# A change to a kernel

A Trainium2 kernel in raw Bass. Each change is traced through the code before it is run; then its result is given, and at the end why.

## The inputs

From the reference program:

~~~python
D_MODEL = 1024
BATCH = 1
SEQ = 256
DEPTH = 2
D_A = D_MODEL // 2
HEAD_A = 64
N_HEADS_A = D_A // HEAD_A
LORA_DECAY = 64
LORA_ICLR = 64
LORA_GATE = 128
N_DIR = 2
C_RWKV = 3 * D_A + N_DIR * LORA_DECAY + N_DIR * LORA_ICLR + LORA_GATE
RWKV_SPLITS = [D_A, 2 * D_A, 3 * D_A, 3 * D_A + N_DIR * LORA_DECAY,
               3 * D_A + N_DIR * LORA_DECAY + N_DIR * LORA_ICLR]
DECAY_SCALE = math.exp(-0.5)
GN_EPS = 64e-5
HEAD_B = 64
D_B = D_MODEL // 2
N_HEADS_B = D_B // (2 * HEAD_B)
C_ATTN = 3 * D_B
ALIBI_MAX_EXP = 8.0
Q_BLOCK = 128
N_BRANCH = 2
C_IN = C_RWKV + C_ATTN + N_BRANCH * D_MODEL
D_FF = ((8 * D_MODEL // 3 + 127) // 128) * 128
NORM_EPS = 1e-6
GRID_W = 64
CTX_LEN = 256
N_EVEN = (DEPTH + 1) // 2
N_ODD = DEPTH // 2
HEAD_DIM = 64
ATTN_HEADS = 8
KV_HEADS = 2
GQA_GROUP = ATTN_HEADS // KV_HEADS
WINDOW = 128
ATTN_BLOCK = 128
ROPE_BASE = 10000.0
GMLP_GROUPS = 8
GMLP_DIM = 64
CHUNK = 128
Q_W = ATTN_HEADS * HEAD_DIM
KV_W = KV_HEADS * HEAD_DIM
def setup_inputs(seed=0):
    out = dict(first_inputs(seed))
    for name, value in second_inputs(seed + 1).items():
        if name != "x":
            out[name + "_2"] = value
    return out
def setup_inputs(seed=0):
    import zlib
    import numpy as np
    out = dict(_drawn_inputs(seed))
    spreads = {}
    factors = {'norm_ffn1': 3.026,
     'k_k': 5.515,
     'ln_x_g': 5.241,
     'ln_x_b': 4.5,
     'q_gain': 4.32,
     'k_gain': 4.563,
     'subln_g': 3.882,
     'norm_ffn2': 3.954,
     'ctx_2': 3.808,
     'norm1_g_2': 6.81,
     'norm2_g_2': 35.608,
     'attn_sink_2': 8.0,
     'gmlp_b_s_2': 32.531,
     'pool_scale_2': 30.259}
    for name, (base, spread) in spreads.items():
        noise = np.random.default_rng([zlib.crc32(name.encode()), seed]).standard_normal(out[name].shape)
        drawn = base * np.exp(spread * noise) if base else spread * noise
        out[name] = __import__('jax').numpy.asarray(drawn.astype(out[name].dtype))
    for name, factor in factors.items():
        out[name] = (out[name] * factor).astype(out[name].dtype)
    return out
~~~

## The kernel

This version passes the check below. Parts that the changes do not touch are left out, as marked.

~~~python
import math
from contextlib import ExitStack
import numpy as np
import concourse.bass as bass
from concourse import mybir
F32 = mybir.dt.float32
F32R = mybir.dt.float32r
U32 = mybir.dt.uint32
ALU = mybir.AluOpType
ACT = mybir.ActivationFunctionType
AX = mybir.AxisListType
P = 128
D = 1024
SEQ = 256
NT = SEQ // P
KC = D // P
DEPTH = 2
BANK = 512
DA = D // 2
HA = 64
NHA = DA // HA
LORA = 64
C_RWKV = 3 * DA + 3 * P
C_ATTN = 3 * DA
C_IN = C_RWKV + C_ATTN + 2 * D
D_FF = ((8 * D // 3 + 127) // 128) * 128
NF = D_FF // P
# ... lines 28 to 30 left out
CH = 64
# ... lines 32 to 37 left out
PH, NK, TOPK = 8, 128, 16
# ... lines 39 to 42 left out
HEADS = NT * PH
TILE = KC * BANK
PIECES = 4
WPROJ = 384
def constant_table():
    parts = {}
# ... lines 49 to 56 left out
    before = [row < col, row > col]
# ... lines 58 to 72 left out
    place, at, flat = {}, 0, []
# ... lines 74 to 77 left out
        place[name] = (at, n, shape)
# ... lines 79 to 92 left out
        lo, hi = np.clip(t - w // 2, 0, SEQ), np.clip(t + w // 2, 0, SEQ)
# ... lines 94 to 97 left out
    def __init__(self, nc, eng, vector):
        self.nc, self.eng, self.on_vector = nc, eng, vector
# ... lines 100 to 102 left out
    def tt(self, out, a, b, op, free=False):
        self._order(free)
        return self.nc.vector.tensor_tensor(out, a, b, op)
    def mul(self, out, a, b, free=False):
        return self.tt(out, a, b, ALU.mult, free)
    def add(self, out, a, b, free=False):
        return self.tt(out, a, b, ALU.add, free)
    def sub(self, out, a, b, free=False):
        return self.tt(out, a, b, ALU.subtract, free)
    def ts(self, out, a, s1, op0, s2=None, op1=None, free=False):
        self._order(free)
        if op1 is None:
            return self.nc.vector.tensor_scalar(out, a, s1, None, op0)
        return self.nc.vector.tensor_scalar(out, a, s1, s2, op0, op1)
    def stt(self, out, a, s, b, op0, op1, free=False):
        self._order(free)
        return self.nc.vector.scalar_tensor_tensor(out=out, in0=a, scalar=s, in1=b, op0=op0, op1=op1)
    def dot(self, out, a, b, total, free=False):
# ... lines 121 to 123 left out
    def sum(self, out, a, free=False):
        self._order(free)
        return self.nc.vector.reduce_sum(out, a, AX.X)
    def max(self, out, a, free=False):
        self._order(free)
        return self.nc.vector.reduce_max(out, a, AX.X)
    def copy(self, out, a, free=False):
        self._order(free)
        if self.on_vector:
            return self.nc.vector.tensor_copy(out, a)
        return self.nc.scalar.copy(out, a)
    def recip(self, out, a, free=False):
        self._order(free)
        return self.nc.vector.reciprocal(out, a)
    def fn(self, out, a, func, scale=1.0, bias=0.0, total=None, free=False):
        self._order(free)
        kw = {} if total is None else {"accum_out": total}
        return self.nc.scalar.activation(out, a, func, bias=bias, scale=scale, **kw)
class Semaphores:
    def __init__(self, nc, ctx, names):
        self.sets = [{name: ctx.enter_context(nc.semaphore(f"{name}_{half}")) for name in names} for half in range(2)]
        self.now = 0
# ... lines 146 to 151 left out
class Kernel:
    def __init__(self, nc, ctx, sems):
        self.nc, self.ctx = nc, ctx
        self.sem, self.names = Semaphores(nc, ctx, sems), 0
        self.rows = [ctx.enter_context(nc.semaphore(f"row{r}")) for r in range(RING)]
        self.row_uses = [0] * RING
        self.arrived = [ctx.enter_context(nc.semaphore(f"arrived{u}")) for u in range(6)]
        self.fills = [0] * 6
        self.preloaded = False
        self.table, self.place = constant_table()
        self.table_dram = nc.inline_tensor(self.table, name="shape_constants").ap()
        self.C = self.sb("constants", [P, self.table.shape[1]])
        self.X = self.sb("residual", [P, NT, D])
        self.cond = self.sb("conditions", [P, 2 * KC])
        self.gains = self.sb("gain_columns", [P, DEPTH * 3 * KC])
        self.squares = self.sb("square_sums", [P, NT, 2])
        self.junk = self.sb("squares_out", [P, BANK])
        self.raw = self.sb("raw_weights", [P, 2, TILE])
        self.ps = ctx.enter_context(nc.psum_tensor("banks", [P, 8, BANK], F32))
    def sb(self, name, shape, dt=F32, ctx=None):
        self.names += 1
        return (ctx or self.ctx).enter_context(self.nc.sbuf_tensor(f"{name}_{self.names}", shape, dt))
# ... lines 174 to 187 left out
    def clear(self):
        self.nc.gpsimd.sem_clear(self.sem.span())
        self.sem.now = 1 - self.sem.now
# ... lines 191 to 196 left out
def load_stage(k, pairs, ahead=None):
# ... lines 198 to 209 left out
    turned, copied_v, copied_s = k.sem["turned"], k.sem["copied_v"], k.sem["copied_s"]
    ident = k.const("ident")
# ... lines 212 to 243 left out
def norm_stage(k, x, gain, out, scale_row=None, shift_row=None, ahead=None, turned_to=None, extra=()):
# ... lines 245 to 249 left out
        g = k.sb("gain", [P, D], ctx=c)
        junk = k.sb("junk", [P, D], ctx=c)
        ss = k.sb("square_sums", [P, NT], ctx=c)
        rs = k.sb("root", [P, NT], ctx=c)
# ... lines 254 to 272 left out
                        act.wait_ge(k.sem["turned"], n + 1)
                        o.copy(group(turned_to.hi, n), k.bank(n, 4, P), free=True).then_inc(k.sem["copied_s"], 1)
# ... lines 275 to 279 left out
                        pe.wait_ge(k.sem["stored"], n // 2 + 1)
# ... lines 281 to 284 left out
                        last.then_inc(k.sem["turned"], 1)
# ... lines 286 to 300 left out
                    last.then_inc(k.sem["stored"], 1)
                if turned_to is not None:
                    for n in range(2 * NT):
                        dve.wait_ge(k.sem["copied_s"], n + 1)
# ... lines 305 to 316 left out
class Split:
    def __init__(self, hi, lo):
        self.hi, self.lo = hi, lo
    def __getitem__(self, at):
        return Split(self.hi[at], self.lo[at])
    def rearrange(self, *a, **kw):
        return Split(self.hi.rearrange(*a, **kw), self.lo.rearrange(*a, **kw))
def split_sb(k, name, shape, ctx):
    return Split(k.sb(name + "_hi", shape, F32R, ctx), k.sb(name + "_lo", shape, F32R, ctx))
def keep_warm(k, bank, n):
    for _ in range(n):
        k.nc.tensor.matmul(k.bank(bank), k.const("ident"), k.C[:, 0:BANK], start=True, stop=True)
def multiply(nc, out, lhs, rhs, start, stop):
    nc.tensor.matmul(out, lhs.hi, rhs.hi, start=start, stop=False)
    nc.tensor.matmul(out, lhs.hi, rhs.lo, start=False, stop=False)
    return nc.tensor.matmul(out, lhs.lo, rhs.hi, start=False, stop=stop)
def turn_split_stage(k, jobs):
    nc = k.nc
    turned, high, low = k.sem["turned"], k.sem["copied_s"], k.sem["copied_v"]
# ... lines 336 to 342 left out
                    last = nc.tensor.transpose(k.bank(n % 8)[:, c * P:c * P + P], src, k.const("ident"))
                last.then_inc(turned, 1)
        @block.scalar
        def _(act):
            for n, (sources, dst) in enumerate(jobs):
                act.wait_ge(turned, n + 1)
                nc.scalar.copy(dst.hi, k.bank(n % 8, len(sources), P)).then_inc(high, 1)
# ... lines 350 to 356 left out
class Weights:
    def __init__(self, tiles, pieces, depth=2, start=0):
        self.tiles, self.pieces, self.depth, self.start = tiles, pieces, depth, start
    def place(self, t, u):
        return ((u if self.depth == 2 else t) + self.start) % self.depth
    def sem(self, t, u):
        return self.place(t, u) + (0 if self.depth == 2 else 2)
    def raw(self, k, t, u):
        room = k.raw[:, :, :].rearrange("p a n -> p (a n)")
        n = 2 * TILE // self.depth
        return room[:, self.place(t, u) * n:(self.place(t, u) + 1) * n]
    def load(self, k, sp, t, u):
        for at, shape, src in self.pieces(t):
# ... lines 370 to 373 left out
            sp.dma_start(dst, src).then_inc(k.arrived[self.sem(t, u)], 16)
    def per_tile(self):
        return 16 * len(self.pieces(0))
# ... lines 377 to 379 left out
    def ready(self, before):
        return sorted((max([t for t in range(before.tiles) if set(before.quarters(t)) & set(self.quarters(n))], default=-1), n)
                      for n in range(min(self.depth, self.tiles)))
    def each(self, eng, lo, hi, body):
        if self.depth == 2:
            steps(eng, lo, hi, body)
        else:
            for t in range(lo, hi):
                body(t, t % 2, t // 2)
# ... lines 389 to 398 stand in the diff
    return Weights(kc // step, lambda t: [(0, (step, D), view[:, bass.ds(t * step, step), :])], 4, start)
def half_weights(w, lo, hi):
    view = w.rearrange("(k p) n -> p k n", p=P)
    half = KC // 2
# ... lines 403 to 407 left out
    k.preloaded = True
class SideSums:
# ... lines 410 to 413 left out
    def __init__(self, k, tiles, sums, ctx_sums, which, room):
        self.k, self.tiles, self.sums, self.ctx_sums, self.which = k, tiles, sums, ctx_sums, which
        self.w, self.acc = room
    def load(self, sp, i):
        if i < len(self.which):
            sp.dma_start(self.w[:, i % 2, :], self.tiles[self.which[i]]).then_inc(self.k.sem[f"side_in{i % 2}"], 16)
# ... lines 420 to 433 left out
    def end(self, sp):
        for i in range(max(0, len(self.which) - 4), len(self.which), 2):
            sp.wait_ge(self.k.sem[f"side_out{i // 2 % 2}"], self.stores(i))
    def make(self, o, i):
# ... lines 438 to 443 left out
        for kc_ in range(self.HALF):
            o.eng.drain()
            w = self.w[:, i % 2, kc_ * BANK:(kc_ + 1) * BANK]
            for who in range(2 if n // 2 in self.BOTH else 1):
                at = who * KC + n % 2 * self.HALF + kc_
                acc, c = self.acc[:, u, who], k.cond[:, at:at + 1]
                if n % 2 == 0 and kc_ == 0:
                    last = o.ts(acc, w, c, ALU.mult, free=True)
                else:
# ... lines 453 to 491 stand in the diff
            act.wait_ge(changed, b + 1)
        o.fn(k.junk[:, :], k.X[:, b // 2, b % 2 * BANK:(b % 2 + 1) * BANK], ACT.Square,
             total=k.squares[:, b // 2, b % 2:b % 2 + 1])
def stream(k, block, wts, ahead, size, parts, done, done_per, finish_steps, act_steps=None, side=None, head=None, act_end=None):
    nc = k.nc
    high, low = k.sem["high"], k.sem["low"]
    tiles, per = wts.tiles, wts.per_tile()
    base = [f * 1 for f in k.fills]
# ... lines 500 to 502 left out
    def pieces(t):
        if isinstance(t, int) and t == 0:
            return [slice(n * size // PIECES, (n + 1) * size // PIECES) for n in range(PIECES)]
        return [slice(0, size)]
    @block.sync
    def _(sp):
        for t in range(first, min(depth, tiles)):
            wts.load(k, sp, t, t % 2)
        for last, n in early:
            if last < 0:
                ahead.load(k, sp, n, n % 2)
        def load(t, u, m):
            sp.wait_ge(low, t + (PIECES - depth))
            wts.load(k, sp, t, u)
        if side is None:
# ... lines 518 to 525 stand in the diff
                if t > depth:
                    side.step(sp, t - depth - 1)
        for last, n in early:
            if last >= 0:
                sp.wait_ge(low, last + PIECES)
# ... lines 531 to 534 left out
    def _(act):
        def part(t, u, m):
            sem = wts.sem(t, u)
            raw = wts.raw(k, t, u)
            act.wait_ge(k.arrived[sem], (m if depth == 2 else t // depth) * per + (base[sem] + per))
            if not (isinstance(t, int) and t < 2):
# ... lines 541 to 556 stand in the diff
        if act_steps is not None:
            act_steps(act, o, tiles - 1, (tiles - 1) % 2)
        if act_end is not None:
            act_end(act, o)
    @block.vector
    def _(dve):
        o = Ops(nc, dve, True)
        def part(t, u, m):
            raw = wts.raw(k, t, u)
            for n, cs in enumerate(pieces(t)):
# ... lines 567 to 577 stand in the diff
        if side is None:
            wts.each(dve, 1, tiles, both)
        else:
            for t in range(1, tiles):
# ... lines 582 to 584 left out
    for t in range(tiles):
        k.fills[wts.sem(t, t % 2)] += per
    k.preloaded = ahead is not None
def wait_split(k, pe, t, part, n_parts):
    if isinstance(t, int) and t == 0:
        if part * PIECES % n_parts == 0:
            pe.wait_ge(k.sem["low"], part * PIECES // n_parts + 1)
    elif part == 0:
        pe.wait_ge(k.sem["low"], t + PIECES)
def slot(parts, u, **dims):
    names = " ".join(dims)
    return parts[:, u, :].rearrange(f"p ({names}) -> p {names}", **dims)
def linear_stage(k, lhs, wts, width, finish, ahead=None, groups=NT, head=None):
    nc = k.nc
    summed, drained = k.sem["summed"], k.sem["drained"]
    size = KC * width
    with ExitStack() as c, nc.Block() as block:
        parts = split_sb(k, "weight_parts", [P, 2, size], c)
        @block.tensor
        def _(pe):
            def tile(t, u, m):
                w = slot(parts, u, k=KC, n=width)
# ... lines 607 to 621 stand in the diff
        def finish_steps(dve, o, t, u):
            for j in range(groups):
                dve.wait_ge(summed, t * groups + (j + 1))
                finish(o, t, j, k.bank(u * groups + j)[:, 0:width]).then_inc(drained, 1)
        stream(k, block, wts, ahead, size, parts, summed, groups, finish_steps, head=head)
    k.clear()
def linear_sum_stage(k, lhsT, kc, wts, finish, ahead=None, side=None, squares=False):
    nc = k.nc
    used = k.sem["used"]
    step = kc // wts.tiles
    with ExitStack() as c, nc.Block() as block:
        parts = split_sb(k, "weight_parts", [P, 2, step * D], c)
        @block.tensor
        def _(pe):
            for t in range(wts.tiles):
                w = slot(parts, t % 2, k=step, n=D)
                for b in range(2 * NT):
                    j, half = b // 2, b % 2
                    for s in range(step):
                        if j == 0 and (t == 0 or b + s == 0):
                            wait_split(k, pe, t, 2 * s + half, 2 * step)
# ... lines 643 to 645 left out
                    if t == wts.tiles - 1:
                        last.then_inc(k.sem["summed"], 1)
                if t < wts.tiles - 1:
                    last.then_inc(used, 1)
        def finish_steps(dve, o, t, u):
            if isinstance(t, int) and t == wts.tiles - 1:
                for b in range(2 * NT):
                    dve.wait_ge(k.sem["summed"], b + 1)
                    last = finish(o, b // 2, b % 2, k.bank(b))
                    if squares:
                        last.then_inc(k.sem["stored"], 1)
# ... lines 657 to 722 stand in the diff
    size = KC // 2 * BANK
    cw = C_RWKV // 4
    l0 = 3 * DA
    r, kx = p[:, :, 0:DA], p[:, :, DA:2 * DA]
    base = [f * 1 for f in k.fills]
    order = (3, 0, 1, 2)
    with ExitStack() as c:
        wl = k.sb("lora_w", [P, 3, DA], ctx=c)
        bias = k.sb("lora_bias", [P, 2, 2, DA], ctx=c)
        per = k.sb("per_channel", [P, 3, DA], ctx=c)
        low = k.sb("low", [P, NT, 3 * P], ctx=c)
        lowT = k.sb("lowT", [P, 3, SEQ], ctx=c)
        nrm = k.sb("norms", [P, NT, NHA], ctx=c)
        parts = split_sb(k, "weight_parts", [P, 2, size], c)
# ... lines 737 to 796 left out
                        last = nc.tensor.transpose(k.bank(4 + j)[:, n * P:(n + 1) * P], low[:, j, n * P:(n + 1) * P], k.const("ident"))
# ... lines 798 to 830 left out
                def squash(dst, first):
                    for n in range(4):
                        act.wait_ge(S["biased"], first + n + 1)
                        o.fn(dst[:, n // 2, n % 2, :], dst[:, n // 2, n % 2, :], ACT.Sigmoid, free=True).then_inc(S["squashed"], 1)
# ... lines 835 to 943 left out
        k.preloaded = False
# ... lines 945 to 956 left out
        gate = kx
# ... lines 958 to 977 left out
    def __init__(self, names):
        self.names = names
# ... lines 980 to 988 left out
class QkNorm:
    HEADS = 2 * NHA
    def __init__(self, k, qk, bonus, v, gate, lamc, rows_, columns, ln, out, c):
        self.k, self.qk, self.bonus, self.v, self.gate, self.lamc = k, qk, bonus, v, gate, lamc
# ... lines 993 to 998 left out
        self.cols = k.sb("qk_gains", [P, 2], ctx=c)
        self.ss = k.sb("qk_squares", [P, NT, self.HEADS], ctx=c)
        self.junk = k.sb("qk_squares_out", [P, HA], ctx=c)
        self.loaded = 16 * 8
    def load(self, sp):
        S = self.k.sem
        gain, bias, vectors, sub = self.rows
# ... lines 1006 to 1009 left out
        for dst, src in loads:
# ... lines 1011 to 1015 left out
        S = self.k.sem
# ... lines 1017 to 1025 left out
        act.wait_ge(self.k.sem["drained"], 1)
# ... lines 1027 to 1030 left out
        S = self.k.sem
# ... lines 1032 to 1050 left out
        j, part = (level - 1) // 2, (level - 1) % 2
# ... lines 1052 to 1066 left out
    cols = [slice(h * HA, h * HA + HA) for h in range(NHA)]
    chunks = [slice(ch * CH, ch * CH + CH) for ch in range(2)]
# ... lines 1069 to 1095 left out
            def _(sp):
                norm.load(sp)
# ... lines 1098 to 1310 left out
def finish_mixers(k, proj, y, qT, move, fresh, gained, rest, lam, gain_col, sub_gain, out, ahead):
    nc = k.nc
    C = k.const
    S = k.sem
# ... lines 1315 to 1320 left out
    with ExitStack() as c:
# ... lines 1322 to 1334 left out
        with nc.Block() as block:
            @block.sync
            def _(sp):
                sp.dma_start(alibi[:, :, :, :], table).then_inc(S["loaded"], 16)
                preload(k, sp, ahead)
                sp.wait_ge(S["loaded"], 16)
# ... lines 1341 to 1379 left out
                        nc.tensor.matmul(spot(n)[:, mm, :], C("ident"), alibi[:, j, h, :], start=True, stop=False)
# ... lines 1381 to 1481 left out
            def _(dve):
# ... lines 1483 to 1522 left out
                for n in range(N + 2):
# ... lines 1524 to 1530 left out
                    if n == N:
                        dve.wait_ge(S["y_rooted"], 1)
                        o.recip(var[:, :, :], var[:, :, :], free=True)
                        o.mul(mean[:, :, :], mean[:, :, :], var[:, :, :]).then_inc(S["y_shifted"], 1)
# ... lines 1535 to 1542 left out
                o.ts(ss[:, :, :], ss[:, :, :], 1.0 / P, ALU.mult, EPS, ALU.add, free=True).then_inc(S["reduced"], 1)
# ... lines 1544 to 1546 left out
                heads = lambda j: out[:, j, :].rearrange("p (h n) -> p h n", h=NHB)
                for j in range(NT):
                    o.mul(heads(j), heads(j), spread(ss[:, j, :], P), free=j > 0)
                for j in range(NT):
# ... lines 1551 to 1558 stand in the diff
    mat = lambda name: a[name][l]
    w_proj = row_weights(mat("w_in"), C_RWKV // WPROJ, WPROJ, start=1)
# ... lines 1561 to 1568 stand in the diff
        flat = lambda name: a[name].rearrange("l h n -> l (h n)")[bass.ds(l, 1), :]
        lamc = k.sb("lambda_constants", [P, 2], ctx=c)
        gates = proj[:, :, C_RWKV + C_ATTN:]
# ... lines 1572 to 1579 left out
        for br in range(2):
            def gated(o, j, half, bank, br=br):
# ... lines 1582 to 1587 left out
        mT = split_sb(k, "mergedT", [P, KC, SEQ], c)
        turn_tokens(k, gates[:, :, 0:D], mT, KC)
        def residual(o, j, half, bank):
# ... lines 1591 to 1597 stand in the diff
    room = k.raw[:, :, :].rearrange("p a n -> p (a n)")
    block_of = lambda rows_, n: rows_[:, n * BANK:(n + 1) * BANK]
    jobs = ([(block_of(room, n), block_of(cm, n)) for n in range(4)]
# ... lines 1601 to 1611 left out
    def load(sp, dst, l, which, sem):
        for blk, half, n, many in which:
            sp.dma_start(dst[:, blk * BANK:(blk + many) * BANK],
                         a["mod_sums"][half][:, n * BANK:(n + many) * BANK]).then_inc(sem, 16)
# ... lines 1616 to 1638 left out
                nc.tensor.matmul(k.bank(n), ones[:, :], src, start=True, stop=True).then_inc(S["summed"], 1)
# ... lines 1640 to 1654 left out
    def __init__(self, k, mod, ones, bias):
        self.k, self.ones = k, ones
        self.rows_ = [mod[:, (4 + n) * BANK:(5 + n) * BANK] for n in range(8)]
        self.bias = [bias[:, n * BANK:(n + 1) * BANK] for n in range(8)]
# ... lines 1659 to 1664 left out
                pe.wait_ge(k.sem["copied_v"], n - 3)
# ... lines 1666 to 1669 left out
                               stop=True).then_inc(k.sem["summed"], 1)
# ... lines 1671 to 1673 left out
            act.wait_ge(k.sem["summed"], n + 1)
            o.copy(self.rows_[n], k.bank((4 + n) % 8), free=True).then_inc(k.sem["drained"], 1)
def norm_pair_stage(k, jobs, gain, extra, ahead, beside):
    nc = k.nc
    S = k.sem
    group = lambda to, n: to[:, n % 2 * 4:n % 2 * 4 + 4, n // 2 * P:n // 2 * P + P]
    halves = [(i, j) for i in range(2) for j in range(NT)]
    with ExitStack() as c:
        raw_gain = k.sb("gain", [P, D], ctx=c)
        g = k.sb("scaled_gains", [P, 2, D], ctx=c)
        junk = k.sb("junk", [P, D], ctx=c)
        ss = k.sb("square_sums", [P, 2 * NT], ctx=c)
        rs = k.sb("root", [P, 2 * NT], ctx=c)
# ... lines 1687 to 1717 left out
                        last = nc.tensor.transpose(k.bank(n)[:, i * P:(i + 1) * P], out[:, n % 4 // 2, at:at + P], k.const("ident"))
# ... lines 1719 to 1751 left out
    both = np.stack([np.stack([cos, cos], 2), np.stack([-sin, sin], 2)], 1).astype(np.float32)
# ... lines 1753 to 1771 left out
    S = k.sem
# ... lines 1773 to 1804 left out
                        nc.tensor.matmul(k.bank((n + e) % 4)[:, 0:SEQ], C("ident"), room.window[:, j, :],
                                         start=False, stop=True).then_inc(S["summed"], 1)
# ... lines 1807 to 2006 left out
    def __init__(self, room, w):
        self.room, self.view = room, w.rearrange("(k p) n -> p k n", p=P)
    def load(self, k, sp, which):
        for t in which:
            sp.dma_start(self.room[:, t, :].rearrange("p (k n) -> p k n", k=KC),
                         self.view[:, :, t * 256:(t + 1) * 256]).then_inc(k.arrived[0 if which is self.FIRST else 1], 16)
# ... lines 2013 to 2066 left out
    def step(self, o, n, part):
        return (self.keys, self.pairs, self.places, self.finish)[part](o, n)
class Norm:
    def __init__(self, k, rs, h, i, j, gain, shift=None, added=None):
        self.k, self.rs, self.i, self.j, self.gain, self.shift = k, rs[:, j:j + 1], i, j, gain, shift
        self.h, self.added = h, added
# ... lines 2073 to 2080 left out
    def act_root(self, act, o):
        act.wait_ge(self.k.sem["reduced"], self.i + 1)
        o.fn(self.rs, self.rs, ACT.Sqrt, free=True).then_inc(self.k.sem["rooted"], 1)
# ... lines 2084 to 2098 left out
    def dve(self, dve, o):
        self.dve_sums(dve, o)
        self.dve_scale(dve, o)
class OutHead:
    NORMS = 0
# ... lines 2104 to 2142 left out
    def act(self, act, o):
        self.copies(act, o.copy, 0, self.k.sem["shifted"])
# ... lines 2145 to 2159 left out
class PoolHead:
    NORMS = 1
# ... lines 2162 to 2340 left out
def peer(k, a, l, mods, ones, h, room, wts=None, out=None):
# ... lines 2342 to 2348 left out
    with ExitStack() as c:
# ... lines 2350 to 2433 left out
                def gate(n):
                    dve.wait_ge(S["gate_exped"], n + 1)
                    o.recip(tot[:, n:n + 1], tot[:, n:n + 1])
                    o.ts(best[:, n], best[:, n], tot[:, n:n + 1], ALU.mult).then_inc(S["gates_ready"], 1)
# ... lines 2438 to 2537 left out
        if wts is not None:
            for t in range(wts.tiles):
                k.fills[wts.sem(t, t % 2)] += wts.per_tile()
# ... lines 2541 to 2546 left out
SEMAPHORES = (["loaded", "turned", "copied_v", "copied_s", "squared", "rooted", "reduced", "summed", "drained",
               "used", "pre_done", "biased", "squashed", "shifted", "delta", "lows_mixed", "lows_made", "lows_turned", "lows_copied", "lora_made",
               "kk_summed", "kd_made", "exped", "masked", "prod", "got",
               "grown", "done", "stored", "dotted", "gates_ready", "written", "chosen", "gate_exped", "side_in0", "side_in1",
# ... lines 2551 to 2557 stand in the diff
        w_first = [pair_weights(a["ffn1_in"][l], D_FF, l) for l in range(DEPTH)]
        load_stage(k, [(k.C[:, :], k.table_dram), (k.cond[:, :], a["cond_columns"]), (k.gains[:, :], a["gain_columns"]), (k.X[:, :, :], a["x"][0].rearrange("(j p) d -> p j d", p=P))], w_first[0])
        with ExitStack() as c:
# ... lines 2561 to 2569 left out
                def _(act):
                    o = Ops(nc, act, False)
                    square_pieces(k, act, o, None)
                    o.fn(k.cond[:, :], k.cond[:, :], ACT.Silu)
# ... lines 2574 to 2612 left out
~~~

## The check

Each version is built for the chip and then run in the instruction-level simulator with its race detector on. The run must end, and the outputs must be finite and agree with the reference within bounds. A version can fail by a data race, a semaphore race, a deadlock, NaN or inf, wrong values, a read of memory that it has not written, or a refusal by the build. The simulator fills memory that was never written with NaN and refuses most reads of bytes that still belong to an earlier tile. The race detector takes semaphore waits and drains, with what follows from them, as order. Queue order serves between TensorE's matmuls and transposes, except in the row-tile case below; on another engine it does not order a compute instruction's write after an earlier compute instruction's read, whatever the distance. It also counts as data races, when nothing orders them, two engines on one PSUM bank and 32-partition quadrant, reads included; two matmuls from different row tiles of one tiling mode into one bank and quadrant; and two Pool instructions in which different Q7 cores both read or both write the same 16 partitions, the cores being counted from each operand's start partition. A wait on an engine's compute instruction covers its earlier compute instructions. Most reads of SBUF or PSUM bytes last written under another tensor's name are refused, padding included.

## Change 1, to the kernel above

~~~diff
--- before.py
+++ after.py
@@ -389,10 +389,19 @@
 def row_weights(w, tiles, width, kc=KC, **places):
     view = w.rearrange("(k p) n -> p k n", p=P)
     return Weights(tiles, lambda t: [(0, (kc, width), view[:, :, bass.ds(t * width, width)])], **places)
+class PairWeights(Weights):
+    def __init__(self, w, cols, start=0):
+        super().__init__(cols // 256, None, start=start)
+        self.view, self.cols = w.rearrange("(k p) n -> p k n", p=P), cols
+    def load(self, k, sp, t, u):
+        dst = self.raw(k, t, u).rearrange("p (k h n) -> p k h n", k=KC, h=2)
+        for h in range(2):
+            sp.dma_start(dst[:, :, h, :], self.view[:, :, bass.ds(t * 256 + h * self.cols, 256)]).then_inc(
+                k.arrived[self.sem(t, u)], 16)
+    def per_tile(self):
+        return 32
 def pair_weights(w, cols, start=0):
-    view = w.rearrange("(k p) n -> p k n", p=P)
-    return Weights(cols // 256, lambda t: [(h * KC * 256, (KC, 256), view[:, :, bass.ds(t * 256 + h * cols, 256)])
-                                           for h in range(2)], start=start)
+    return PairWeights(w, cols, start)
 def sum_weights(w, kc, start=0):
     view = w.rearrange("(k p) n -> p k n", p=P)
     step = 2
@@ -453,39 +462,55 @@
                     last = o.stt(acc, w, c, acc, ALU.mult, ALU.add, free=True)
         last.then_inc(k.sem["side_done"], 1)
 class NormHead:
+    PAIRS = KC // PIECES
     def __init__(self, k, gain, hT, xn, rs):
         self.k, self.gain, self.hT, self.xn, self.rs = k, gain, hT, xn, rs
-    def act_root(self, act, o):
+    def bank(self, j, c):
+        return self.k.bank(4 + 2 * j + c // 4)[:, c % 4 * P:(c % 4 + 1) * P]
+    def act(self, act, o, cast_piece):
         act.wait_ge(self.k.sem["reduced"], 1)
         o.fn(self.rs[:, :], self.rs[:, :], ACT.Sqrt).then_inc(self.k.sem["rooted"], 1)
-    def dve_scale(self, dve, o):
+        for n in range(PIECES):
+            cast_piece(n)
+            self.act_copies(act, o, 0, range(n * self.PAIRS, (n + 1) * self.PAIRS))
+        self.act_copies(act, o, 1, range(KC))
+    def act_copies(self, act, o, j, which):
+        k = self.k
+        for c in which:
+            act.wait_ge(k.sem["turned"], j * KC + c + 1)
+            o.fn(self.hT.hi[:, c, j * P:(j + 1) * P], self.bank(j, c), ACT.Copy, scale=self.gain(c),
+                 free=True).then_inc(k.sem["copied_s"], 1)
+    def dve(self, dve, o, low_piece):
         k, rs = self.k, self.rs
         o.add(rs[:, :], k.squares[:, :, 0], k.squares[:, :, 1])
         o.ts(rs[:, :], rs[:, :], 1.0 / D, ALU.mult, EPS, ALU.add).then_inc(k.sem["reduced"], 1)
         dve.wait_ge(k.sem["rooted"], 1)
         o.recip(rs[:, :], rs[:, :])
-        for j in range(NT):
-            o.ts(self.xn[:, j, :], k.X[:, j, :], rs[:, j:j + 1], ALU.mult, free=j > 0).then_inc(k.sem["stored"], 1)
-    def turn(self, pe):
+        self.dve_scale(o, 0, False)
+        for n in range(PIECES):
+            low_piece(n)
+            self.dve_lows(dve, o, 0, range(n * self.PAIRS, (n + 1) * self.PAIRS))
+            if n == 0:
+                self.dve_scale(o, 1, True)
+        self.dve_lows(dve, o, 1, range(KC))
+    def dve_scale(self, o, j, free):
+        o.ts(self.xn[:, j, :], self.k.X[:, j, :], self.rs[:, j:j + 1], ALU.mult, free=free).then_inc(self.k.sem["stored"], 1)
+    def dve_lows(self, dve, o, j, which):
         k = self.k
-        keep_warm(k, 0, 4)
-        for j in range(NT):
-            pe.wait_ge(k.sem["stored"], j + 1)
-            for c in range(KC):
-                last = k.nc.tensor.transpose(k.bank(c)[:, j * P:(j + 1) * P], self.xn[:, j, c * P:(c + 1) * P], k.const("ident"))
-                if j == NT - 1:
-                    last.then_inc(k.sem["turned"], 1)
-    def act_copies(self, act, o):
+        for c in which:
+            dve.wait_ge(k.sem["copied_s"], j * KC + c + 1)
+            o.stt(self.hT.lo[:, c, j * P:(j + 1) * P], self.bank(j, c), self.gain(c),
+                  self.hT.hi[:, c, j * P:(j + 1) * P].bitcast(F32), ALU.mult, ALU.subtract, free=True).then_inc(k.sem["copied_v"], 1)
+    def turn(self, pe, j):
         k = self.k
+        if j == 0:
+            keep_warm(k, 0, 2)
+        pe.wait_ge(k.sem["stored"], j + 1)
         for c in range(KC):
-            act.wait_ge(k.sem["turned"], c + 1)
-            o.fn(self.hT.hi[:, c, :], k.bank(c)[:, 0:SEQ], ACT.Copy, scale=self.gain(c), free=True).then_inc(k.sem["copied_s"], 1)
-    def dve_lows(self, dve, o):
-        k = self.k
-        for c in range(KC):
-            dve.wait_ge(k.sem["copied_s"], c + 1)
-            o.stt(self.hT.lo[:, c, :], k.bank(c)[:, 0:SEQ], self.gain(c), self.hT.hi[:, c, :].bitcast(F32), ALU.mult,
-                  ALU.subtract, free=True).then_inc(k.sem["copied_v"], 1)
+            k.nc.tensor.transpose(self.bank(j, c), self.xn[:, j, c * P:(c + 1) * P],
+                                  k.const("ident")).then_inc(k.sem["turned"], 1)
+    def ready(self, pe, j, kc):
+        pe.wait_ge(self.k.sem["copied_v"], j * KC + kc + 1)
 def square_pieces(k, act, o, changed):
     for b in range(2 * NT):
         if changed is not None:
@@ -518,8 +543,6 @@
             wts.each(sp, depth, tiles, load)
         else:
             side.load(sp, 0)
-            if head is not None:
-                sp.wait_ge(k.sem["turned"], KC)
             side.load(sp, 1)
             for t in range(depth, tiles):
                 load(t, t % 2, t // 2)
@@ -541,16 +564,20 @@
                 act.wait_ge(done, t * done_per - done_per)
             for cs in pieces(t):
                 nc.scalar.copy(parts.hi[:, u, cs], raw[:, cs]).then_inc(high, 1)
+        def first_piece(n):
+            raw, cs = wts.raw(k, 0, 0), pieces(0)[n]
+            if n == 0:
+                act.wait_ge(k.arrived[wts.sem(0, 0)], base[wts.sem(0, 0)] + per)
+            nc.scalar.copy(parts.hi[:, 0, cs], raw[:, cs]).then_inc(high, 1)
         o = Ops(nc, act, False)
         def both(t, u, m):
             part(t, u, m)
             if act_steps is not None:
                 act_steps(act, o, t - 1, 1 - u)
         if head is not None:
-            head.act_root(act, o)
-        part(0, 0, 0)
-        if head is not None:
-            head.act_copies(act, o)
+            head.act(act, o, first_piece)
+        else:
+            part(0, 0, 0)
         if tiles > 1:
             both(1, 1, 0)
         wts.each(act, 2, tiles, both)
@@ -567,11 +594,14 @@
                 dve.wait_ge(high, n + 1 if isinstance(t, int) and t == 0 else t + PIECES)
                 nc.vector.tensor_tensor(parts.lo[:, u, cs], raw[:, cs], parts.hi[:, u, cs].bitcast(F32),
                                         ALU.subtract).then_inc(low, 1)
+        def first_piece(n):
+            raw, cs = wts.raw(k, 0, 0), pieces(0)[n]
+            dve.wait_ge(high, n + 1)
+            nc.vector.tensor_tensor(parts.lo[:, 0, cs], raw[:, cs], parts.hi[:, 0, cs].bitcast(F32), ALU.subtract).then_inc(low, 1)
         if head is not None:
-            head.dve_scale(dve, o)
-        part(0, 0, 0)
-        if head is not None:
-            head.dve_lows(dve, o)
+            head.dve(dve, o, first_piece)
+        else:
+            part(0, 0, 0)
         def both(t, u, m):
             part(t, u, m)
             finish_steps(dve, o, t - 1, 1 - u)
@@ -607,15 +637,15 @@
                 for j in range(groups):
                     if not (isinstance(t, int) and t < 2):
                         pe.wait_ge(drained, t * groups + (j + 1 - 2 * groups))
+                    if head is not None and isinstance(t, int) and t == 0:
+                        head.turn(pe, j)
                     for kc_ in range(KC):
+                        if head is not None and isinstance(t, int) and t == 0:
+                            head.ready(pe, j, kc_)
                         if j == 0:
-                            if head is not None and isinstance(t, int) and t == 0:
-                                pe.wait_ge(k.sem["copied_v"], kc_ + 1)
                             wait_split(k, pe, t, kc_, KC)
                         last = multiply(nc, k.bank(u * groups + j)[:, 0:width], lhs(kc_, j), w[:, kc_, :], kc_ == 0, kc_ == KC - 1)
                     last.then_inc(summed, 1)
-            if head is not None:
-                head.turn(pe)
             for t in range(min(2, wts.tiles)):
                 tile(t, t, 0)
             steps(pe, 2, wts.tiles, tile)
@@ -657,66 +687,217 @@
         stream(k, block, wts, ahead, step * D, parts, used, 1, finish_steps, side=side,
                act_end=(lambda act, o: square_pieces(k, act, o, k.sem["stored"])) if squares else None)
     k.clear()
-def linear_turned_stage(k, rhs, wts, halves, finish, pre=None, ahead=None, side=None, head=None):
+def swiglu(k, gain, w_in, w_out, ahead, side_part):
     nc = k.nc
-    summed, drained, pre_done = k.sem["summed"], k.sem["drained"], k.sem["pre_done"]
-    size = halves * KC * 256
-    with ExitStack() as c, nc.Block() as block:
-        parts = split_sb(k, "weight_parts", [P, 2, size], c)
-        @block.tensor
-        def _(pe):
-            def tile(t, u, m):
-                w = slot(parts, u, h=halves, k=KC, n=256)
-                for s in range(2):
-                    if not (isinstance(t, int) and t < 2):
-                        pe.wait_ge(drained, t * 2 + (s - 3))
-                    for h in range(halves):
-                        for kc_ in range(KC):
-                            if s == 0:
-                                if head is not None and h == 0 and isinstance(t, int) and t == 0:
-                                    pe.wait_ge(k.sem["copied_v"], kc_ + 1)
-                                wait_split(k, pe, t, h * KC + kc_, halves * KC)
-                            last = multiply(nc, k.bank(2 * u + s)[:, h * SEQ:(h + 1) * SEQ],
-                                            w[:, h, kc_, s * P:s * P + P], rhs[:, kc_, :], kc_ == 0, kc_ == KC - 1)
-                    last.then_inc(summed, 1)
-            if head is not None:
-                head.turn(pe)
-            for t in range(min(2, wts.tiles)):
-                tile(t, t, 0)
-            steps(pe, 2, wts.tiles, tile)
-        def finish_steps(dve, o, t, u):
-            for s in range(2):
-                v = 2 * u + s
-                dve.wait_ge(summed if pre is None else pre_done, t * 2 + (s + 1))
-                finish(o, t * 2 + s, v, k.bank(v)).then_inc(drained, 1)
-        def act_steps(act, o, t, u):
-            for s in range(2):
-                v = 2 * u + s
-                act.wait_ge(summed, t * 2 + (s + 1))
-                pre(o, t * 2 + s, v, k.bank(v)).then_inc(pre_done, 1)
-        stream(k, block, wts, ahead, size, parts, summed, 2, finish_steps, None if pre is None else act_steps, side, head)
-    k.clear()
-def swiglu(k, gain, w_in, w_out, ahead, side_part):
+    S = k.sem
+    IN, OUT = w_in.tiles, w_out.tiles
+    size, quarter = KC * BANK, 2 * D
+    base = [f * 1 for f in k.fills]
+    makes = {t: t - 1 for t in range(1, 9)}
+    late_makes = {1: 8, 3: 9, 5: 10, 7: 11}
     with ExitStack() as c:
         room = k.sb("side_weights", [P, 2, SideSums.HALF * BANK], ctx=c), k.sb("side_sums", [P, 2, 2, BANK], ctx=c)
         hT = split_sb(k, "normedT", [P, KC, SEQ], c)
         rs = k.sb("root", [P, NT], ctx=c)
         actT = split_sb(k, "hiddenT", [P, NF, SEQ], c)
+        gated = k.sb("hidden", [P, 4, 256], ctx=c)
+        parts = split_sb(k, "weight_parts", [P, 2, size], c)
         xn = room[0][:, 1, :].rearrange("p (j n) -> p j n", j=NT)
-        gated = k.sb("silu_gate", [P, 4, SEQ], ctx=c)
-        hidden = k.sb("hidden", [P, 2, SEQ], ctx=c)
-        def pre(o, n, v, bank):
-            return o.fn(gated[:, v, :], bank[:, 0:SEQ], ACT.Silu, free=True)
-        def finish(o, n, v, bank):
-            o.mul(hidden[:, v % 2, :], gated[:, v, :], bank[:, SEQ:], free=True)
-            hi, lo = (x[:, bass.ds(n, 1), :].rearrange("p a n -> p (a n)") for x in (actT.hi, actT.lo))
-            o.copy(hi, hidden[:, v % 2, :])
-            return o.sub(lo, hidden[:, v % 2, :], hi.bitcast(F32))
-        linear_turned_stage(k, hT, w_in, 2, finish, pre, w_out, side_part(0, room), NormHead(k, gain, hT, xn, rs))
-        def residual(o, j, half, bank):
-            x = k.X[:, j, half * BANK:(half + 1) * BANK]
-            return o.stt(x, bank, 0.5, x, ALU.mult, ALU.add, free=True)
-        linear_sum_stage(k, actT, NF, w_out, residual, ahead, side_part(1, room), squares=True)
+        side, head = side_part(room), NormHead(k, gain, hT, xn, rs)
+        cut = size // PIECES
+        place = lambda x, n: x.rearrange("p u n -> p (u n)")[:, (n + 2) % 4 * quarter:((n + 2) % 4 + 1) * quarter]
+        ring = Split(parts.hi[:, :, :], parts.lo[:, :, :])
+        acc = (6, 7, 2, 3)
+        def in_low(t):
+            return t + PIECES
+        def out_low(n):
+            return IN - 1 + PIECES + n + 1
+        with nc.Block() as block:
+            @block.sync
+            def _(sp):
+                side.load(sp, 0)
+                sp.wait_ge(S["turned"], 2 * KC)
+                side.load(sp, 1)
+                for t in range(2, IN):
+                    sp.wait_ge(S["low"], in_low(t - 2))
+                    w_in.load(k, sp, t, t % 2)
+                    if t > 2:
+                        side.step(sp, t - 3)
+                for n in range(4):
+                    sp.wait_ge(S["low"], in_low(IN - 2 + n // 2))
+                    w_out.load(k, sp, n, n % 2)
+                for n in range(4, OUT):
+                    sp.wait_ge(S["low"], out_low(n - 4))
+                    w_out.load(k, sp, n, n % 2)
+                    if n - 4 in late_makes:
+                        side.step(sp, late_makes[n - 4])
+                side.step(sp, late_makes[7])
+                for last, n in [] if ahead is None else ahead.ready(w_out):
+                    sp.wait_ge(S["low"], out_low(last))
+                    ahead.load(k, sp, n, n % 2)
+                side.end(sp)
+            @block.tensor
+            def _(pe):
+                def sums(t, j):
+                    w = slot(parts, t % 2, k=KC, n=BANK)
+                    if t >= 2:
+                        pe.wait_ge(S["drained"], (t - 2) * NT + j + 1)
+                    for kc_ in range(KC):
+                        if t == 0:
+                            head.ready(pe, j, kc_)
+                        if j == 0:
+                            wait_split(k, pe, t, kc_, KC)
+                        last = multiply(nc, k.bank(t % 2 * NT + j), hT[:, kc_, j * P:(j + 1) * P], w[:, kc_, :],
+                                        kc_ == 0, kc_ == KC - 1)
+                    last.then_inc(S["summed"], 1)
+                def turn(t):
+                    pe.wait_ge(S["drained"], (t + 1) * NT)
+                    if t >= 2:
+                        pe.wait_ge(S["hid_low"], t - 1)
+                    for s in range(2):
+                        for j in range(NT):
+                            last = nc.tensor.transpose(k.bank(4 + t % 2)[:, s * SEQ + j * P:s * SEQ + (j + 1) * P],
+                                                       gated[:, t % 2 * NT + j, s * P:(s + 1) * P], k.const("ident"))
+                    last.then_inc(S["hid_turned"], 1)
+                def out_sums(n, which):
+                    w = place(ring, n).rearrange("p (s n) -> p s n", n=D)
+                    for b in which:
+                        j, half = b // 2, b % 2
+                        if n == 0 and b == 2:
+                            pe.wait_ge(S["drained"], (IN - 1) * NT)
+                        for s in range(2):
+                            last = multiply(nc, k.bank(acc[b]), actT[:, n * 2 + s, j * P:(j + 1) * P],
+                                            w[:, s, half * BANK:(half + 1) * BANK], n + s == 0, n == OUT - 1 and s == 1)
+                        if n == OUT - 1:
+                            last.then_inc(S["done"], 1)
+                    return last
+                head.turn(pe, 0)
+                sums(0, 0)
+                head.turn(pe, 1)
+                sums(0, 1)
+                for t in range(1, IN):
+                    sums(t, 0)
+                    turn(t - 1)
+                    sums(t, 1)
+                for n in range(OUT - 2):
+                    pe.wait_ge(S["low"], out_low(n))
+                    pe.wait_ge(S["hid_low"], n + 1)
+                    out_sums(n, range(4)).then_inc(S["used"], 1)
+                    if n == 0:
+                        turn(IN - 1)
+                pe.wait_ge(S["low"], out_low(OUT - 1))
+                pe.wait_ge(S["hid_low"], IN)
+                for j in range(NT):
+                    for n in range(OUT - 2, OUT):
+                        out_sums(n, range(2 * j, 2 * j + 2))
+            @block.scalar
+            def _(act):
+                o = Ops(nc, act, False)
+                def first_piece(n):
+                    sem = w_in.sem(0, 0)
+                    if n == 0:
+                        act.wait_ge(k.arrived[sem], base[sem] + w_in.per_tile())
+                    nc.scalar.copy(parts.hi[:, 0, n * cut:(n + 1) * cut],
+                                   w_in.raw(k, 0, 0)[:, n * cut:(n + 1) * cut]).then_inc(S["high"], 1)
+                def cast(t):
+                    sem = w_in.sem(t, t % 2)
+                    act.wait_ge(k.arrived[sem], base[sem] + (t // 2 + 1) * w_in.per_tile())
+                    if t >= 2:
+                        act.wait_ge(S["summed"], (t - 1) * NT)
+                    nc.scalar.copy(parts.hi[:, t % 2, :], w_in.raw(k, t, t % 2)).then_inc(S["high"], 1)
+                def cast_out(n):
+                    sem = w_out.sem(n, n % 2)
+                    act.wait_ge(k.arrived[sem], base[sem] + (n // 4 + 1) * w_out.per_tile())
+                    if n < 4:
+                        act.wait_ge(S["summed"], (IN - 1 + n // 2) * NT)
+                    else:
+                        act.wait_ge(S["used"], n - 3)
+                    nc.scalar.copy(place(ring.hi, n), w_out.raw(k, n, n % 2)).then_inc(S["high"], 1)
+                def squash(t, j):
+                    act.wait_ge(S["summed"], t * NT + j + 1)
+                    o.fn(gated[:, t % 2 * NT + j, :], k.bank(t % 2 * NT + j)[:, 0:256], ACT.Silu, free=True).then_inc(S["squashed"], 1)
+                def hidden_high(t):
+                    act.wait_ge(S["hid_turned"], t + 1)
+                    o.copy(actT.hi[:, 2 * t:2 * t + 2, :], k.bank(4 + t % 2, 2, SEQ), free=True).then_inc(S["hid_high"], 1)
+                head.act(act, o, first_piece)
+                for t in range(1, IN):
+                    cast(t)
+                    squash(t - 1, 0)
+                    if t >= 2:
+                        hidden_high(t - 2)
+                    squash(t - 1, 1)
+                cast_out(0)
+                cast_out(1)
+                squash(IN - 1, 0)
+                hidden_high(IN - 2)
+                squash(IN - 1, 1)
+                cast_out(2)
+                cast_out(3)
+                hidden_high(IN - 1)
+                for n in range(4, OUT):
+                    cast_out(n)
+                for b in range(2 * NT):
+                    act.wait_ge(S["stored"], NT + b + 1)
+                    o.fn(k.junk[:, :], k.X[:, b // 2, b % 2 * BANK:(b % 2 + 1) * BANK], ACT.Square,
+                         total=k.squares[:, b // 2, b % 2:b % 2 + 1])
+            @block.vector
+            def _(dve):
+                o = Ops(nc, dve, True)
+                def first_piece(n):
+                    cs = slice(n * cut, (n + 1) * cut)
+                    dve.wait_ge(S["high"], n + 1)
+                    nc.vector.tensor_tensor(parts.lo[:, 0, cs], w_in.raw(k, 0, 0)[:, cs], parts.hi[:, 0, cs].bitcast(F32),
+                                            ALU.subtract).then_inc(S["low"], 1)
+                def split(t):
+                    dve.wait_ge(S["high"], in_low(t))
+                    nc.vector.tensor_tensor(parts.lo[:, t % 2, :], w_in.raw(k, t, t % 2), parts.hi[:, t % 2, :].bitcast(F32),
+                                            ALU.subtract).then_inc(S["low"], 1)
+                def split_out(n):
+                    dve.wait_ge(S["high"], out_low(n))
+                    nc.vector.tensor_tensor(place(ring.lo, n), w_out.raw(k, n, n % 2), place(ring.hi, n).bitcast(F32),
+                                            ALU.subtract).then_inc(S["low"], 1)
+                def gate(t, j):
+                    v = t % 2 * NT + j
+                    dve.wait_ge(S["squashed"], t * NT + j + 1)
+                    o.mul(gated[:, v, :], gated[:, v, :], k.bank(v)[:, 256:], free=True).then_inc(S["drained"], 1)
+                def hidden_low(t):
+                    dve.wait_ge(S["hid_high"], t + 1)
+                    hs = slice(2 * t, 2 * t + 2)
+                    o.sub(actT.lo[:, hs, :], k.bank(4 + t % 2, 2, SEQ), actT.hi[:, hs, :].bitcast(F32),
+                          free=True).then_inc(S["hid_low"], 1)
+                head.dve(dve, o, first_piece)
+                for t in range(1, IN):
+                    split(t)
+                    gate(t - 1, 0)
+                    if t >= 2:
+                        hidden_low(t - 2)
+                    gate(t - 1, 1)
+                    if t in makes:
+                        side.make(o, makes[t])
+                split_out(0)
+                split_out(1)
+                gate(IN - 1, 0)
+                hidden_low(IN - 2)
+                gate(IN - 1, 1)
+                side.make(o, late_makes[1])
+                split_out(2)
+                split_out(3)
+                hidden_low(IN - 1)
+                side.make(o, late_makes[3])
+                for n in range(4, OUT):
+                    split_out(n)
+                    if n in late_makes:
+                        side.make(o, late_makes[n])
+                for b in range(2 * NT):
+                    j, half = b // 2, b % 2
+                    dve.wait_ge(S["done"], b + 1)
+                    x = k.X[:, j, half * BANK:(half + 1) * BANK]
+                    o.stt(x, k.bank(acc[b]), 0.5, x, ALU.mult, ALU.add, free=True).then_inc(S["stored"], 1)
+        for wts in (w_in, w_out):
+            for t in range(wts.tiles):
+                k.fills[wts.sem(t, t % 2)] += wts.per_tile()
+        k.preloaded = ahead is not None
+        k.clear()
 def prepare(k, hT, wts, p, mu, w0, w2, a0, a2, g2, k_k, k_a, r_k, sig, kk, kd, beta, bonus, lamc, lam_now, t1):
     nc = k.nc
     S = k.sem
@@ -1551,8 +1732,8 @@
                     o.mul(heads(j), heads(j), over(sub_gain[:, :], NHB), free=j > 0)
         k.clear()
 def first_layer(k, l, a, lam_tab, w_first, ahead):
-    def side(*which):
-        return lambda part, room: SideSums(k, a["mod_tiles"][l], a["mod_sums"][l], a["ctx_mod_sums"][l], which[part], room)
+    def side(which):
+        return lambda room: SideSums(k, a["mod_tiles"][l], a["mod_sums"][l], a["ctx_mod_sums"][l], which, room)
     def gain(n):
         return lambda c: k.gains[:, bass.ds(l * (3 * KC) + (n * KC + c), 1)]
     row = lambda name: a[name][bass.ds(l, 1), :]
@@ -1561,8 +1742,8 @@
     w_br = [sum_weights(a["w_branch"][l, br], 4, 2 * br) for br in range(2)]
     w_mix = sum_weights(mat("w_out"), KC)
     w_up = pair_weights(mat("ffn2_in"), D_FF)
-    swiglu(k, gain(0), w_first, sum_weights(mat("ffn1_out"), NF, 3), w_proj,
-           side(range(0, 6), range(6, 12)))
+    after = lambda w: 2 * (1 + w.start) % 4
+    swiglu(k, gain(0), w_first, sum_weights(mat("ffn1_out"), NF, after(w_first)), w_proj, side(range(0, 12)))
     with ExitStack() as c:
         proj = k.sb("projected", [P, NT, C_IN], ctx=c)
         oa = k.sb("branch_a", [P, NT, DA], ctx=c)
@@ -1591,7 +1772,7 @@
             x = k.X[:, j, half * BANK:(half + 1) * BANK]
             return o.add(x, x, bank, free=True)
         linear_sum_stage(k, mT, KC, w_mix, residual, w_up, squares=True)
-    swiglu(k, gain(2), w_up, sum_weights(mat("ffn2_out"), NF, 3), ahead, side(range(12, 18), range(18, 24)))
+    swiglu(k, gain(2), w_up, sum_weights(mat("ffn2_out"), NF, after(w_up)), ahead, side(range(12, 24)))
 def modulations(k, a, mods, ones, bias, cm, cx):
     nc = k.nc
     S = k.sem
@@ -2551,7 +2732,7 @@
                "side_done", "side_out0", "side_out1", "part_in0", "part_in1", "part_in2"]
               + ["lam_exped", "qk_turned", "qk_out", "state_made", "state_kept", "y_whole", "y_squared", "y_varied",
                  "y_rooted", "y_shifted", "y_normed", "out_squared", "roped", "gelued", "v_normed", "units_mixed", "rows_made"]
-              + ["high", "low"] + [f"{e}_lane{g}" for e in ("pe", "act", "dve") for g in range(2)])
+              + ["high", "low", "hid_turned", "hid_high", "hid_low"] + [f"{e}_lane{g}" for e in ("pe", "act", "dve") for g in range(2)])
 def build(nc, a, out):
     with ExitStack() as ctx:
         k = Kernel(nc, ctx, SEMAPHORES)
~~~

### Trace

Step 1, the hunks in order.
- `PairWeights`: two DMAs per tile into a raw half viewed `(k h n)`; 32 counts per tile on `arrived`.
- `NormHead`: its transposes move to `self.k.bank(4 + 2 * j + c // 4)[:, c % 4 * P:...]`, banks 4 to 7; `turned`, `copied_s`, `copied_v` now count 16 blocks; PE turns one token half at a time.
- `stream`, sync: the wait on `turned` before `side.load(sp, 1)` goes.
- `stream`, ACT and DVE: `first_piece` is handed to the head.
- `linear_stage`: `head.turn` and `head.ready` per j.
- `linear_turned_stage` is removed and `swiglu` becomes one block: banks 0-3 for input sums, 4-5 for hidden transposes, 6, 7, 2, 3 for output sums; `hid_*` semaphores; a weight ring in `parts`.
- `first_layer`: one side range, `after(w)` as w_out's start.
- `SEMAPHORES`: three names.

Step 2, sizes and layout. D_FF is 2816, so NF = 22, IN = 11, OUT = 11. A w_in tile is 8 x 2 x 256 = 4096 columns, one raw half. `slot(parts, t % 2, k=KC, n=BANK)` takes chunk k as 512 columns, gate in 0:256 and the other branch in 256:512. `squash` reads `[:, 0:256]` and `gate` reads `[:, 256:]`, so the branches keep their places. The last DMA column is 10 x 256 + 2816 + 256 = 5632, the matrix width. The layout holds.

Step 3, can w_out's first loads overwrite live raw data? With start 0, tile 9 lies in half 1, quarters 2 and 3. `after` gives 2, so n = 0, 1 take quarters 2, 3 and n = 2, 3 take 0, 1. The waits are `in_low(9)` = 13 and `in_low(10)` = 14; `low` reaches 4 from the first pieces and t + 4 after tile t. With start 1, `after` gives 0 and tile 9 is in half 0: the same match. For n = 4 the wait is `out_low(0)` = 15, the count after output tile 0. `low` follows `high`, so both readers are covered.

Step 4, the split ring. `place` puts n = 0, 1 in quarters 2, 3 (slot 1, tile 9) and n = 2, 3 in slot 0 (tile 10). `cast_out` waits on `summed` 20 for n = 0, 1 and 22 for n = 2, 3, which are the ends of tiles 9 and 10. For n = 4 it waits on `used` 1, and for n = 10 on `used` 7; PE gives nine. No overwrite here.

Step 5, the head's banks by hand, j = 0. PE runs
`k.nc.tensor.transpose(self.bank(j, c), ...).then_inc(k.sem["turned"], 1)`
for c = 0..7. c = 0 writes bank 4 columns 0:128, c = 1 bank 4 columns 128:256, c = 2 and 3 the rest of bank 4; c = 4..7 fill bank 5. Between c = 0 and c = 1 PE waits on nothing; its only waits in `turn` are on `stored`, before the loop.

ACT runs `act.wait_ge(k.sem["turned"], j * KC + c + 1)`, which at c = 0 is `turned` >= 1, then reads `self.bank(0, 0)`, in bank 4, all 128 partitions. Does anything put PE's c = 1 write of bank 4 before or after this read? ACT has seen only `turned` 1, which covers PE through c = 0. PE does not wait on `copied_s` or `copied_v` until `head.ready`, after all eight transposes. The `cast_piece(0)` in front adds waits on `arrived` only. Nothing orders them.

The Trainium skill's page on PSUM says that two engines touching one bank and quadrant collide even at disjoint columns, and that the hardware does not arbitrate. The check counts the same. The pair is a data race.

Step 6, ACT against DVE in the same bank. DVE's `dve_lows` waits on `copied_s` >= 1 and reads `self.bank(0, 0)` in bank 4. ACT, having given that increment, goes to c = 1 and reads `self.bank(0, 1)`, also bank 4, once `turned` is 2. No wait of ACT covers DVE's read, nor does DVE wait for ACT's second read. Two reads from different engines in one bank count too, by the skill and by the check. In the removed code, `k.bank(c)` gave each c its own bank, `turned` rose only with the last token half, and ACT and DVE followed one another within a bank. That separation is lost. For j = 1 the same pattern recurs in banks 6 and 7.

Step 7, the hidden path. `turn(t)` writes bank 4 + t % 2 with one increment after four transposes; ACT reads the whole bank after `hid_turned`, DVE after `hid_high`, and `turn(t + 2)` waits on `hid_low` t + 1. In banks 0-3, `gate` follows `squashed` and PE waits on `drained`. Output banks 2 and 3 wait for `drained` 20, tile 9. These are ordered. `gated` slot reuse is covered by `summed`, since PE issued `turn(t - 2)` before `sums(t, j)`.

Step 8, deadlock. At t = 2, ACT does `cast(2)` (`summed` 2), `squash(1, 0)`, then `hidden_high(0)`, which needs `turn(0)`; PE reaches that after `sums(1, 0)` and `drained` 2, given by `gate(0, 1)` on DVE in its t = 1 trip. At the end `out_sums(0)` needs `low` 15, from `split_out(0)`, which DVE issues before `gate(10, 0)`, and `hid_low` 1. `hidden_high(10)` needs `turn(10)`, after `out_sums(0)`. No cycle appears in the printed lines. `SideSums.step` is left out, so its counts stay unverified.

Step 9, side room. `xn` aliases `room[0][:, 1, :]`; `side.load(sp, 1)` waits on `turned` 16, when all transposes have read it. This closes.

Step 10, weighing. The arithmetic, ring and waits of the new block appear sound. The head packs four transposes into one bank but signals each singly, so PE writes and ACT reads bank 4 unordered, and ACT and DVE read it unordered as well. This is met in the first `swiglu`, at its start, before any other suspect place, and no wait depends on schedule to remove it. A PSUM bank conflict reported as a data race is the forecast.

Verdict before the run: it fails with a data race (chance of passing: 4 in 100).

### Result

The version failed with a data race.

~~~text
PsumBankConflict: PSUM bank conflict (core 0): Activation READ(banks) and the earlier PE WRITE(banks) both use PSUM bank 4, partitions 0-31, and nothing orders them: the earlier instruction is PE instruction #6 and engine Activation is only synchronized with PE instructions through #3.
Prior Instruction I-205 :  PE Matmult out=[dt.float32@banks_set+2432:[[4096, 128], [1, 128]]] in=[dt.float32@constants_1_set:[[2770, 128], [1, 128]], dt.float32@side_weights_9_set+2432:[[4096, 128], [1, 128]]] start_tensor_calc=True stop_tensor_calc=True is_transpose=True tile_size=(128, 128) tile_position=(0, 0)  update:S[turned_0]++1
Current Instruction I-1152 : ACT Activation wait:S[turned_0]>=1 out=[dt.float32r@normedT_hi_11_set:[[2048, 128], [1, 128]]] in=[dt.float32@banks_set+2048:[[4096, 128], [1, 128]], 0, dt.float32@gain_columns_4_set:[[48, 128], [1, 1]], 0] func=ActivationFunctionType.Copy  update:S[copied_s_0]++1
~~~

## Trying a fix

Steps 5 and 6 found it. Activation reads `self.bank(0, 0)` at offset 2048 with `turned` at 1, covering PE through #3; PE #6 writes offset 2432, `bank(0, 3)`, in bank 4. A repair must order PE, ACT and DVE per bank, in both halves.

~~~diff
--- before.py
+++ after.py
@@ -478,5 +478,5 @@
         k = self.k
         for c in which:
-            act.wait_ge(k.sem["turned"], j * KC + c + 1)
+            act.wait_ge(k.sem["turned"], j * KC + (c // 4 + 1) * 4)
             o.fn(self.hT.hi[:, c, j * P:(j + 1) * P], self.bank(j, c), ACT.Copy, scale=self.gain(c),
                  free=True).then_inc(k.sem["copied_s"], 1)
@@ -499,5 +499,5 @@
         k = self.k
         for c in which:
-            dve.wait_ge(k.sem["copied_s"], j * KC + c + 1)
+            dve.wait_ge(k.sem["copied_s"], j * KC + (c // 4 + 1) * 4)
             o.stt(self.hT.lo[:, c, j * P:(j + 1) * P], self.bank(j, c), self.gain(c),
                   self.hT.hi[:, c, j * P:(j + 1) * P].bitcast(F32), ALU.mult, ALU.subtract, free=True).then_inc(k.sem["copied_v"], 1)
~~~

ACT now enters a bank after its four transposes, and DVE after ACT's four copies, at counts 4, 8, 12 and 16. ACT's casts and copies need no low part, so DVE waiting across a piece makes no cycle. `head.ready` still orders `turn(0)` after all readers. The increments stay 16 per semaphore and no space is added. A fault hidden behind this one, perhaps in the left-out side steps, remains the main risk. Chance of passing: 84 in 100.

The patched version passed the check.

The pass confirms that handing over whole banks removes the conflict in the simulator, and the left-out side steps brought no failure there; the patched version was not run on a chip. The patch cures the fault with order per bank only. It gives up ACT's copies beside the transposes into the same bank, and DVE's first low parts and `dve_scale(o, 1, True)` now follow ACT's second cast. Neither edited wait was tested alone. The reason given above that ACT's copies need no low part holds for j = 0 only: for j = 1 they wait on `turned`, which PE raises after `sums(0, 0)`, and that needs `copied_v` 8 and the weight low parts. There is still no cycle, because DVE waits across a piece only for copies of j = 0, and all four casts come before the copies of j = 1.

## Why change 1 failed

The rule that two engines may not use one PSUM bank and quadrant unordered, whichever columns they touch, is the check's, and also the Trainium skill's PSUM page. Before the change each c had its own `k.bank(c)`, `turned` rose only in the last token half, and DVE followed ACT within a bank.

On a chip the values could come out wrong where the accesses overlap: the skill says the hardware does not arbitrate, raises PSUM_COLLISION, and colliding reads mostly return wrong data (not run).

The trace in hindsight. Step 5 decided it. It took chunk 1 as the writer where the message names chunk 3; both belong to the same unordered set. Step 6's second fault, DVE reading a bank while ACT reads the next chunk of it, is not named by the message and was not run alone; the patched version closes it too, through the wait on `copied_s`. Step 8 leaves `SideSums.step` open because its lines are left out; the failure settles nothing about it, though the patched version's pass speaks against a fault there in the simulator.

To carry over. When a change packs several transposes into one PSUM bank, check that every two accesses by different engines to one 32-partition quadrant of it are ordered, reads included. Until the bank is written again, a wait that covers the last transpose before the bank is entered, and one for all of the first reader's accesses before the next reader enters, do this; the next write must also be ordered after all readers, as `head.ready` does here. Making the later access wait for the earlier one each time would do it too.
